# A change to a kernel

A Trainium2 kernel in raw Bass. Each change is traced through the code before it is run; then its result is given, and at the end why.

## The inputs

From the reference program:

~~~python
D_MODEL = 1024
BATCH = 1
SEQ = 128
DEPTH = 1
DEC_BATCH = 1
DEC_SEQ = 1024
PAST_LEN = 128
GRID_W = 64
ML_HEADS = 4
ML_DK = 128
ML_DV = 128
ML_WIDTH = ML_HEADS * ML_DV
HG_HEADS = 4
HG_DK = 128
HG_DV = 128
HG_WIDTH = HG_HEADS * HG_DV
AT_HEADS = 8
AT_KV_HEADS = 2
AT_GROUP = AT_HEADS // AT_KV_HEADS
AT_HD = 64
AT_WIDTH = AT_HEADS * AT_HD
N_BRANCH = 3
BRANCH_W = ML_WIDTH
FFN_HIDDEN = -(-8 * D_MODEL // (3 * 256)) * 256
CHUNK = 64
Q_BLOCK = 128
ROPE_THETA = 10000.0
EPS = 1e-6
IN_SIZES = (ML_HEADS * ML_DK, ML_HEADS * ML_DK, ML_WIDTH, ML_WIDTH, 2 * 2 * ML_HEADS,
            HG_HEADS * HG_DK, 2 * HG_HEADS * HG_DK, HG_WIDTH, HG_WIDTH,
            AT_HEADS * AT_HD, AT_KV_HEADS * AT_HD, AT_KV_HEADS * AT_HD, N_BRANCH * D_MODEL)
IN_COLS = 2 * ML_HEADS * ML_DK + 2 * ML_WIDTH + 4 * ML_HEADS + 3 * HG_HEADS * HG_DK + 2 * HG_WIDTH + (AT_HEADS + 2 * AT_KV_HEADS) * AT_HD + N_BRANCH * D_MODEL
~~~

The reference program's inputs, by name, type and shape:

~~~text
x_prompt: float32 [1, 128, 1024]
x_sample: float32 [1, 1024, 1024]
c: float32 [1, 1024]
cache_k: float32 [1, 1, 128, 2, 64]
cache_v: float32 [1, 1, 128, 2, 64]
state_ml_C: float32 [1, 1, 2, 4, 128, 128]
state_ml_n: float32 [1, 1, 2, 4, 128]
state_ml_m: float32 [1, 1, 2, 4]
state_hg_S: float32 [1, 1, 2, 4, 128, 128]
c_ctx: float32 [1024]
w_ada: float32 [1, 1024, 6144]
b_ada: float32 [1, 6144]
norm1_g: float32 [1, 1024]
norm2_g: float32 [1, 1024]
w_in: float32 [1, 1024, 8464]
ml_gate_b: float32 [1, 2, 2, 4]
ml_norm_g: float32 [1, 512]
hg_lb_logits: float32 [1, 2, 512]
hg_norm_g: float32 [1, 512]
q_norm_g: float32 [1, 64]
k_norm_g: float32 [1, 64]
w_branch: float32 [1, 3, 512, 1024]
w_out: float32 [1, 1024, 1024]
w_ffn_in: float32 [1, 1024, 5632]
w_ffn_out: float32 [1, 2816, 1024]
final_g: float32 [1024]
~~~

## The kernel

This version passes the check below. Parts that the changes do not touch are left out, as marked.

~~~python
from contextlib import ExitStack
import concourse.bass as bass
import numpy as np
from concourse import mybir
F32 = mybir.dt.float32
F32R = mybir.dt.float32r
I32 = mybir.dt.int32
BF16 = mybir.dt.bfloat16
ALU = mybir.AluOpType
ACT = mybir.ActivationFunctionType
AX = mybir.AxisListType
P = 128
D = 1024
KD = D // P
CTX, LAT = 128, 1024
T = CTX + LAT
NT = T // P
TH = T // 3
HT = T // 2
# ... lines 20 to 22 left out
AH, KV, HD = 8, 2, 64
# ... lines 24 to 30 left out
HALF = 256
UNIT = KD * HALF
NTB = 5
# ... lines 34 to 36 left out
FEAT = (0, 1, 2, 3, 4, 5, 6, 8)
NFQ = len(FEAT)
FILLED = (14, 18, 15, 19)
FILL_ALONE = 47
GR = 32 + 4
C_MV, C_MO, C_HI, C_HG, C_AQ, C_AK, C_AV, C_MG = 0, 512, 1024, 1536, 2048, 2560, 2688, 2816
R_MQ, R_MK, R_HQ, R_HF = 0, 4, 8, 12
HL = ((0, 0), (0, 1), (1, 0))
def three_passes(pe, out, lhs, rhs, first, last, onto=False):
    for n, (a, b) in enumerate(HL):
        mm = pe.matmul(out, lhs[a], rhs[b], start=first and n == 0, stop=last and n == 2, skip_group_check=onto)
    return mm
# ... lines 49 to 59 left out
    def sb(self, name, shape, dt=F32):
        return self.stack.enter_context(self.nc.sbuf_tensor(f"{self.tag}_{name}", shape, dt))
    def sem(self, name):
        handle = self.nc.alloc_semaphore(f"{self.tag}_{name}")
        self.sems.append(handle)
        return handle
    def block(self):
        return self.stack.enter_context(self.nc.Block())
class Chain:
    def __init__(self, eng, sem):
        self.eng, self.sem, self.n = eng, sem, 0
        self.i, self.per, self.base = None, 0, 0
    def __call__(self, ins):
        ins.then_inc(self.sem, 1)
        self.n += 1
        self.eng.wait_ge(self.sem, self.value())
        return self.n
    def value(self):
        return self.base + self.n if self.i is None else self.i * self.per + self.base + self.n
    def loop(self, i, per):
        self.base, self.n, self.i, self.per = self.base + self.n, 0, i, per
    def end(self, times):
        assert self.n == self.per, (self.n, self.per)
        self.base, self.n, self.i = self.base + self.per * times, 0, None
# ... lines 84 to 86 left out
        mm = pe.matmul(g.ps[r, bank, :], g.sc[:, k, :], w[:, k, :], start=k < 4, stop=k >= KD - 4)
# ... lines 88 to 90 left out
        mm = pe.matmul(cols[:, 8 * b + 2 * t:8 * b + 2 * t + 2], row[:, t * P:t * P + P], g.sel[:], start=True, stop=True)
    return mm
def columns(v, link, g, cols, n, done, lo=0, hi=KD):
# ... lines 94 to 96 left out
    wide = lambda x: x.unsqueeze(2).broadcast_to([P, hi - lo, 2])
    link(v.tensor_tensor(g.mcol[:, scale, :], cols[:, scale, :], wide(g.vcol[:, b0 + KD + lo:b0 + KD + hi]), ALU.add))
    link(v.tensor_scalar(g.mcol[:, scale, :], g.mcol[:, scale, :], 1.0, None, ALU.add))
    link(v.tensor_tensor(g.mod[:, 2 * n, lo:hi, :], g.mcol[:, scale, :], wide(g.vcol[:, 48 + 8 * n + lo:48 + 8 * n + hi]), ALU.mult))
    v.tensor_tensor(g.mod[:, 2 * n + 1, lo:hi, :], cols[:, shift, :], wide(g.vcol[:, b0 + lo:b0 + hi]), ALU.add).then_inc(done, 1)
def front(nc, g):
    io, ps = g.io, g.ps
    WL = 2 * P
    WK = WL + 16
    NR = 2
# ... lines 107 to 123 stand in the diff
        mg = ph.sb("mg", [P, NT, 2, GR])
        rows = ph.sb("rows", [80, P])
        sig = ph.sb("sig", [P, 16])
        ss, ms, rstd, half = (ph.sb(n, [P, NT]) for n in ("ss", "ms", "rstd", "half"))
        grow = g.grow
        bias, m0 = ph.sb("bias", [GR, 2]), ph.sb("m0", [GR, 1])
# ... lines 130 to 142 stand in the diff
        ident_done, sc_clear, sel_done, sc_done = (ph.sem(n) for n in ("ident_done", "sc_clear", "sel_done", "sc_done"))
        vcol_mm, vcol_done, sig_done, mod_done = (ph.sem(n) for n in ("vcol_mm", "vcol_done", "sig_done", "mod_done"))
        row_mm, row_done, col_mm = ph.sem("row_mm"), ph.sem("row_done"), ph.sem("col_mm")
        xs_done, turned, turn_ev, h_full, h_split = (ph.sem(n) for n in ("xs_done", "turned", "turn_ev", "h_full", "h_split"))
        raw_in = [ph.sem(f"raw_in{i}") for i in range(NR)]
        hi_done, lo_done, blk_done = ph.sem("hi_done"), ph.sem("lo_done"), ph.sem("blk_done")
        t_mm, t_ev, f_mm, f_ev = ph.sem("t_mm"), ph.sem("t_ev"), ph.sem("f_mm"), ph.sem("f_ev")
        t_out = [ph.sem(f"t_out{i}") for i in range(6)]
        f_out = [ph.sem(f"f_out{i}") for i in range(2)]
        dve, gin, cleared, kept, mg_done = (ph.sem(n) for n in ("dve", "gin", "cleared", "kept", "mg_done"))
        g_mm, g_taken, absd, lns, gout = (ph.sem(n) for n in ("g_mm", "g_taken", "absd", "lns", "gout"))
        row_a, row_u, row_ws, row_wk, row_m, ends = (ph.sem(n) for n in ("row_a", "row_u", "row_ws", "row_wk", "row_m", "ends"))
        ada_used, arow_done, turn_mm, sum_mm = (ph.sem(n) for n in ("ada_used", "arow_done", "turn_mm", "sum_mm"))
        col_done, sum_done, brow_in, grow_out = (ph.sem(n) for n in ("col_done", "sum_done", "brow_in", "grow_out"))
        VCOL, COLS, ROWS = ps[:, 7, 0:80], ps[:, 6, 0:32], (4, 5)
        TB = NTB + 1
        NB = TB + NFQ
        UW, UA = {}, {}
        BLOCKS = {3: (0, 1, 2), 4: (3, 4, 5), 5: (6, 7)}
        kinds = []
# ... lines 163 to 172 left out
        w_count = lambda u: kinds[:u + 1].count("w")
        a_count = lambda u: kinds[:u + 1].count("a")
        blk_width = lambda b: WK if b == 0 else 512
        def w_source(b, s):
            if b == 0:
                return io["w_tok_last"][:, s * 4 * WK:(s + 1) * 4 * WK]
            return io["w_tok"][2 * (b - 1) + s] if b < TB else io["w_feat"][b - TB]
        block = ph.block()
        @block.sync
# ... lines 182 to 188 stand in the diff
                sp.dma_start(raw[u % NR][:, 0:width], src).then_inc(raw_in[u % NR], 16)
            def weights(b):
                for s, u in enumerate(UW[b]):
                    load(u, w_source(b, s), 4 * blk_width(b))
            def put(n, x):
                for d in range(2):
                    sp.dma_start(g.gate_dram[:, 2 * n + d, :], x[32 * d:32 * d + HEADS, :]).then_inc(gout, 16)
            at = 0
            for src in (io["b_ada"], io["norm1_g"], io["norm2_g"], io["c_ctx"], io["c"]):
                n = src.shape[0] // P
                sp.dma_start(rows[at:at + n, :], src.rearrange("(r c) -> r c", c=P)).then_inc(rows_in, 16)
# ... lines 200 to 204 left out
            sp.dma_start(ada[0], io["w_ada"][ADA[0]]).then_inc(ada_in[0], 16)
            sp.dma_start(ada[1], io["w_ada"][ADA[1]]).then_inc(ada_in[1], 16)
            weights(0)
            sp.dma_start(ada[2], io["w_ada"][ADA[2]]).then_inc(ada_in[2], 16)
            sp.dma_start(xt[:, 5:NT, :], xs_src(5, 4)).then_inc(x_in[3], 16)
            sp.dma_start(ada[3], io["w_ada"][ADA[3]]).then_inc(ada_in[3], 16)
# ... lines 211 to 217 stand in the diff
                        lo = (2048, 5120)[q // 2] + 512 * (q % 2)
                        for r in range(2):
                            sp.dma_start(brow[32 * q + r:32 * q + r + 1, :], io["b_ada"][lo:lo + 512].rearrange("(a n) -> a n", a=1)).then_inc(brow_in, 16)
                weights(b)
# ... lines 222 to 228 stand in the diff
                    put(1, keep)
# ... lines 230 to 236 left out
                    with nc.allow_non_contiguous_dma(reason="a few small columns"):
# ... lines 238 to 249 stand in the diff
            gp.memset(half[:], -0.5).then_inc(pool, 1)
# ... lines 251 to 255 left out
            for n, (t0, nt) in enumerate(GROUPS):
# ... lines 257 to 260 left out
            gp.wait_ge(turned, 24)
            gp.memset(keep, 1.0).then_inc(kept, 1)
            gp.wait_ge(kept, 1)
            gp.memset(keep[0:HEADS, 0:T:P], 0.0).then_inc(kept, 1)
            gp.memset(keep[32:GR, P - 1:T:P], 0.0).then_inc(kept, 1)
        @block.tensor
        def _(pe):
            def turn(n):
# ... lines 269 to 272 left out
                if gi_ == 2:
                    bank = 4 + n % 2
# ... lines 275 to 278 left out
                else:
                    bank = n % 4
# ... lines 281 to 300 left out
            def tile(b, i):
# ... lines 302 to 304 left out
                bank = n % 6
# ... lines 306 to 375 left out
            pe.wait_ge(t_ev, 1)
# ... lines 377 to 380 left out
            for i in (7, 8):
                pe.wait_ge(t_ev, i - 5)
                for k in range(KD):
                    gate_step(2, k, (i,))
            pe.sem_inc(blk_done, 1)
# ... lines 386 to 392 left out
            for b in range(3, TB):
                for i in range(NT):
                    tile(b, i)
                    for h, a in enumerate(BLOCKS.get(b, ())):
                        if i == 2 * h:
                            product(a, 0)
# ... lines 399 to 418 stand in the diff
        def _(act):
# ... lines 420 to 423 left out
            def keep_turn(n):
                t0, nt = GROUPS[n // KD]
                act.wait_ge(turned, n + 1)
                act.activation(full[:, n % KD, t0 * P:(t0 + nt) * P], ps[:, n % 4, 0:nt * P], ACT.Copy).then_inc(turn_ev, 1)
            def modulate(n, k):
# ... lines 429 to 434 left out
                else:
                    act.wait_ge(turned, 2 * KD + k + 1)
# ... lines 437 to 439 left out
            def hi(b):
                width = 4 * blk_width(b)
                if b >= 2:
                    act.wait_ge(blk_done, b - 1)
                for s, u in enumerate(UW[b]):
                    act.wait_ge(raw_in[u % NR], 16 * (u // NR + 1))
                    act.activation(w[0][b % 2][:, width * s:width * s + width], raw[u % NR][:, 0:width], ACT.Copy).then_inc(hi_done, 1)
            FN = (ACT.Copy, ACT.Copy, ACT.Sigmoid, ACT.Copy, ACT.Silu, ACT.Copy)
            def put_tok(b, i):
                n = NT * b + i
                slot = n % 6
                bank = BANK0[i] if b == 0 else (n - NT) % 6
                width, col = (WL, 512 * NTB) if b == 0 else (512, 512 * b - 512)
                act.wait_ge(t_mm, n + 1)
                if n >= 6:
                    act.wait_ge(t_out[slot], 16 * (n // 6))
                if b == 0:
                    act.wait_ge(cleared, 1)
                    for d in range(2):
                        act.activation(mg[:, i, :, 32 * d:32 * d + HEADS],
                                       ps[:, bank, WL + 8 * d:WL + 8 * d + 8].rearrange("p (y h) -> p y h", y=2), ACT.Copy
                                       ).then_inc(mg_done, 1)
# ... lines 462 to 467 stand in the diff
                if i in (0, 1, 3):
# ... lines 469 to 472 left out
            hi(0)
# ... lines 474 to 494 left out
            hi(1)
            for i in range(3, NT):
                put_tok(0, i)
            for b in range(1, TB):
                if b not in BLOCKS:
# ... lines 500 to 531 stand in the diff
            def lo(b):
                width = 4 * blk_width(b)
                for s, u in enumerate(UW[b]):
                    at = slice(width * s, width * s + width)
                    v.wait_ge(hi_done, w_count(u))
                    v.tensor_tensor(w[1][b % 2][:, at], raw[u % NR][:, 0:width], w[0][b % 2][:, at].bitcast(F32),
                                    ALU.subtract).then_inc(lo_done, 1)
# ... lines 539 to 549 left out
            def copy_rows(a):
                v.wait_ge(ada_used, 2 * a + 2)
                if 1 <= a <= 4:
                    v.wait_ge(turn_mm, a)
                elif a:
                    v.wait_ge(sum_mm, a - 4)
                v.tensor_copy(arow, ps[:, 7, :]).then_inc(arow_done, 1)
            def rows_out(a):
                q = 32 * (a - 4)
                v.wait_ge(sum_mm, a - 3)
                v.wait_ge(brow_in, 128)
                v.tensor_tensor(grow[q:q + 2, :], ps[q:q + 2, 6, :], brow[q:q + 2, :], ALU.add).then_inc(sum_done, 1)
            def gates():
# ... lines 563 to 588 left out
                wide = lambda x: x[:].unsqueeze(2).broadcast_to([GR, NT, P])
# ... lines 590 to 631 left out
            for n in range(2):
                for k in range(KH, KD):
# ... lines 634 to 636 left out
            lo(1)
            lo(2)
# ... lines 639 to 658 stand in the diff
        with nc.sbuf_tensor("fill_rows", [98, 512], F32) as g.grow:
            pass
        third = sb("st2", [P, 512])
# ... lines 662 to 667 stand in the diff
        self.stage = [sb(f"st{i}", [P, TH])[:] for i in range(2)] + [third[:, 0:TH]]
        self.sems = []
        def sem(name):
            self.sems.append(nc.alloc_semaphore(f"fill_{name}"))
            return self.sems[-1]
        self.raw_in = [sem(f"raw_in{i}") for i in range(2)]
        self.out = [sem(f"out{i}") for i in range(3)]
        self.hi, self.lo, self.mm, self.ev = (sem(n) for n in ("hi", "lo", "mm", "ev"))
        self.g, self.rows, self.count = g, rows, len(rows)
        self.tiles = self.count + 2
        self.at = {"PE": 0, "ACT": 0, "DVE": 0, "SP": 0}
        self.pending = None
    def _next(self, who, n, most):
        lo = self.at[who]
        self.at[who] = min(lo + n, most)
        return range(lo, self.at[who])
    def bank(self, u):
        return 6 + u % 2 if u < FILL_ALONE else 7
    def load(self, sp, n):
        for j in self._next("SP", n, self.tiles):
            if j >= 2:
                sp.wait_ge(self.lo, j - 1)
            src = self.g.io["w_fill"][j].rearrange("p (k n) -> p k n", k=KD)
            sp.dma_start(self.raw[j % 2][:], src).then_inc(self.raw_in[j % 2], 16)
    def high(self, act, j):
        s = j % 2
        act.wait_ge(self.raw_in[s], 16 * (j // 2) + 16)
        if j >= 2:
            act.wait_ge(self.mm, 3 * (j - 2) + 3)
        act.activation(self.w[0][s][:], self.raw[s][:], ACT.Copy).then_inc(self.hi, 1)
# ... lines 698 to 727 left out
    def store(self, act, n):
        for u in self._next("ACT", n, 3 * self.count):
            j, t = u // 3, u % 3
            act.wait_ge(self.mm, u + 1)
            if j:
                act.wait_ge(self.out[t], 16 * j)
            act.activation(self.stage[t], self.g.ps[:, self.bank(u), 0:TH], ACT.Copy).then_inc(self.ev, 1)
            if self.pending is not None:
                self.put(act)
            self.pending = u
            if t == 2 and j + 3 < self.tiles:
                self.high(act, j + 2)
# ... lines 740 to 746 left out
def mlstm(nc, g):
    io, ps = g.io, g.ps
    V1 = DK + 1
    SC, TR, CA, CB, YT, CT = range(6)
    OUT = (4, 0, 4)
    with Phase(nc, "mls") as ph:
# ... lines 753 to 772 left out
        sem = {n: ph.sem(n) for n in ("const", "r6", "wsl", "mol", "mask", "misc", "cols", "dx", "wsx", "qw", "smm", "pw",
                                      "kt", "kw", "cmm", "st", "omm", "dve", "y", "sq", "ss", "ms", "rstd", "yn", "ytm",
                                      "yte", "yout", "cout")}
        fill = g.fill
# ... lines 777 to 779 left out
        def _(sp):
            gate = lambda h, lo, hi: g.gate_dram[h, lo:hi, :].rearrange("r t -> (r t)")
            def early(h):
# ... lines 783 to 785 left out
                feat = lambda r: g.feat_dram[(h + r) * P:(h + r) * P + P, :]
# ... lines 787 to 1065 left out
def hgrn(nc, g):
    io, ps = g.io, g.ps
    LEVELS = 8
    OUT = (4, 5, 6)
    with Phase(nc, "hgr") as ph:
        two = lambda name, shape: [ph.sb(f"{name}{s}", shape) for s in range(2)]
        g.first_y = [ph.sb(f"y{n}", [P, 4, TH], F32R) for n in ("hi", "lo")]
# ... lines 1073 to 1087 left out
        sem = {n: ph.sem(n) for n in ("const", "mask", "hfl", "gates", "ini", "lmm", "pc", "upd", "far", "diag", "ktm", "kte",
                                      "smm", "dve", "ynext", "ynext_hi", "omm", "sq", "ss", "ms", "rstd", "yn", "ytm", "yte", "yout", "cout", "st")}
        ph.sems.remove(sem["yout"])
        g.last_y = sem["yout"]
        fill = g.fill
# ... lines 1093 to 1099 left out
            def load(h):
                s = h % 2
                if h >= 2:
                    sp.wait_ge(sem["yout"], 16 * (h - 1))
                tok = lambda c: g.tok_dram[:, h * P + c:h * P + c + P].rearrange("(t p) v -> p t v", p=P)
                for dst, src in ((q[s][:], g.feat_dram[(h + R_HQ) * P:(h + R_HQ) * P + P, :]),
                                 (va[s][:], tok(C_HI)), (hg[s][:], tok(C_HG)),
                                 (s0[s][:, 0, :], io["hg_s0"][0, h * P:h * P + P, :]),
                                 (s0[s][:, 1, :], io["hg_s0"][1, h * P:h * P + P, :]),
                                 (gn[s][:], io["hg_g"][h * P:h * P + P, :])):
                    sp.dma_start(dst, src).then_inc(loaded[s], 16)
# ... lines 1111 to 1424 left out
    io, ps = g.io, g.ps
# ... lines 1426 to 1430 left out
    fill = g.fill
    with Phase(nc, "att") as ph:
        ph.sems += fill.sems + [g.last_y]
        kt = [ph.sb(f"kt{n}", [P, KV, NK * P], F32R) for n in ("hi", "lo")]
# ... lines 1435 to 1450 left out
        u1, u2 = ph.sb("u1", [P, AH, HD // 2]), ph.sb("u2", [P, AH, HD // 2])
# ... lines 1452 to 1465 left out
        sem = {n: ph.sem(n) for n in names.split()}
# ... lines 1467 to 1484 left out
                sp.dma_start(kn[:].rearrange("p t h d -> p t (h d)"), tok(C_AK, KV * HD)).then_inc(sem["load"], 16)
# ... lines 1486 to 1649 left out
                        pe.wait_ge(sem["part"], 2 * i + 2)
                    else:
                        pe.wait_ge(sem["part"], 2 * i + 3)
# ... lines 1653 to 1670 left out
            pe.wait_ge(sem["part"], 1)
# ... lines 1672 to 1692 left out
            def store(units):
                for u in units:
                    act.wait_ge(sem["b0mm"], u + 1)
                    if u >= STAGES:
                        act.wait_ge(sem[f"b0out{u % STAGES}"], 16 * (u // STAGES))
                    act.activation(b0st[u % STAGES][:], ps[:, 6 + u % 2, 0:TH], ACT.Copy).then_inc(sem["b0ev"], 1)
                    if u:
                        put(u - 1)
# ... lines 1701 to 1800 left out
            v.wait_ge(sem["load"], 64)
# ... lines 1802 to 1863 left out
            split(0, sem["part"])
            split(1, sem["part"])
# ... lines 1866 to 1905 left out
                        split(kv, sem["part"])
# ... lines 1907 to 1924 left out
def branch_tile(pe, ps, t, ws, y, banks=None, thirds=range(3)):
# ... lines 1926 to 1932 left out
Q = ((0, 5), (5, 9))
QS_ = tuple(slice(64 * lo, 64 * hi) for lo, hi in Q)
def tail(nc, g):
    io, ps = g.io, g.ps
    KB, NB = 4, 3
    KH = KD // 2
    BL = 512
    with Phase(nc, "tail") as ph:
        wide = g.zb[:, 0:8 * T].rearrange("p (k t) -> p k t", t=T)
        wide_f = g.zf[:, 0:8 * T].rearrange("p (k t) -> p k t", t=T)
        ys = [None, g.ys0[:], wide]
        spare, spare_f = g.ys0[:].rearrange("p k t -> p (k t)"), g.yf[:].rearrange("p t d -> p (t d)")
        raw = [g.wraw[:, UNIT * s:UNIT * s + UNIT] for s in range(2)]
# ... lines 1946 to 1950 left out
        part = [g.xf[:, 4 + i, :] for i in range(2)]
# ... lines 1952 to 1960 left out
        LOW, HIGH = slice(0, KH), slice(KH, KD)
        PLACE = {"b11": (0, LOW, 0), "t1": (0, LOW, 1), "b21": (0, HIGH, 0), "b22": (0, HIGH, 1),
                 "t2": (1, LOW, 1), "t3": (1, HIGH, 0), "t4": (1, HIGH, 1)}
        ORDER = ("b11", "t2", "b21", "t3", "t1", "t4", "b22")
        LATER = ("t2", "b21", "t3", "t1", "t4", "b22")
# ... lines 1966 to 1971 left out
        high = {n: x.rearrange("p (k v n) -> p k v n", k=KH, n=64) for n, x in zip(LATER, blocks)}
        high["b11"] = halves(wide, LOW, 0)
        EARLY, LATE_W = (0, 1, 3, 4), (2, 5, 6)
        slot = {n: freer[:, 5 * D + D * i:6 * D + D * i] for i, n in enumerate(EARLY)}
# ... lines 1976 to 1979 left out
        sums = [g.zf[:, 8 * T + BL * n:8 * T + BL * n + BL] for n in range(4)]
        block_of = lambda x, n: x[:, BL * n:BL * n + BL]
        A11, A12, A21, A22 = range(4)
        SUM = {1: 1, 3: 2, 4: 0, 6: 3}
        PLAIN = {0: A11, 2: A12, 5: A22}
        u1 = [free[:, 1088:1408], free[:, 1408:1664]]
        gs = [free[:, 1664:1984], free[:, 3712:3968]]
        u2 = [free[:, 3136:3456], free[:, 3456:3712]]
        s4_first = free[:, 3456:3968]
        stage = [[free[:, 0:HT], free[:, 2048:2048 + HT]], [free[:, 3968:3968 + HT], g.hole[:, 0:HT]]]
        s1_buf, s2_buf, s4_buf = free[:, 576:1088], free[:, 2624:3136], free[:, 4544:5056]
        BANK = {0: (2, 0), 1: (3, 1), 2: (2, 0), 3: (6, 4), 4: (7, 5), 5: (6, 4), 6: (7, 5)}
        CONTINUES = (2, 5, 6)
# ... lines 1993 to 2012 left out
        CX = 8
# ... lines 2014 to 2042 left out
        pool, rstd_done, xs_done, turned = (ph.sem(n) for n in ("pool", "rstd_done", "xs_done", "turned"))
        scaled, h_full, b_hi, b_lo, t_sum = (ph.sem(n) for n in ("scaled", "h_full", "b_hi", "b_lo", "t_sum"))
        wo_used, t_hi, t_lo = (ph.sem(n) for n in ("wo_used", "t_hi", "t_lo"))
        f_in = [ph.sem(f"f_in{n}") for n in range(2)]
        f_hi, f_lo, f_sum, s4_done = (ph.sem(n) for n in ("f_hi", "f_lo", "f_sum", "s4_done"))
        mm, kept, gate_done, up_done = (ph.sem(n) for n in ("mm", "kept", "gate_done", "up_done"))
# ... lines 2049 to 2155 left out
            def operand(u):
                n, p = divmod(u, NP)
                at, k = PRODUCTS[n][0], k_in[u % 4]
                if u >= 4:
                    sp.wait_ge(k_lo, 2 * u - 6)
                if n < 2:
                    if p == NP - 1:
                        sp.wait_ge(a_out[n], 32 * NP)
                    r = (NP * (3, 5)[n] + p) * P
                    sp.dma_start(raw_operand(u)[:, 0, :], g.a_dram[r:r + P, 0:64]).then_inc(k, 16)
                lo = 1 if n < 2 else 2
                r = (NP * at + p) * P
                sp.dma_start(raw_operand(u)[:, lo:, :], in_units(g.a_dram[r:r + P, 64 * lo - 64:HT])).then_inc(k, 16)
# ... lines 2169 to 2332 left out
            def keep(j, q, at):
                act.wait_ge(mm, at)
                act.activation(u1[q], ps[:, BANK[0][q], 0:width(q)], ACT.Copy).then_inc(kept, 1)
# ... lines 2336 to 2567 left out
                v.tensor_tensor(at("t1"), x[:, LOW, 64:P], x[:, LOW, 0:64], ALU.subtract).then_inc(t_sum, 1)
                v.tensor_tensor(at("t3"), at("b22"), x[:, LOW, 64:P], ALU.subtract).then_inc(t_sum, 1)
                v.wait_ge(t_sum, 4 * i + 1)
                v.tensor_tensor(at("t2"), at("b22"), at("t1"), ALU.subtract).then_inc(t_sum, 1)
                v.wait_ge(t_sum, 4 * i + 3)
                v.tensor_tensor(at("t4"), at("b21"), at("t2"), ALU.subtract).then_inc(t_sum, 1)
            def b11_lo(i):
                v.wait_ge(b_hi, i + 1)
                v.tensor_tensor(low["b11"][:, :, i, :], hm[i % 2][:, LOW, 0:64], high["b11"][:, :, i, :].bitcast(F32),
                                ALU.subtract).then_inc(b_lo, 1)
# ... lines 2578 to 2595 left out
            def first_sum(j, q, at):
                v.wait_ge(mm, at)
                v.wait_ge(kept, 2 * j + q + 1)
                v.tensor_tensor(u1[q], u1[q], ps[:, BANK[1][q], 0:width(q)], ALU.add).then_inc(u1_done, 1)
            def second_sum(j, q, at):
                v.wait_ge(mm, at)
                v.wait_ge(u1_done, 2 * j + q + 1)
                v.tensor_tensor(u2[q], u1[q], ps[:, BANK[3][q], 0:width(q)], ALU.add).then_inc(u2_done, 1)
# ... lines 2604 to 2829 left out
        def _(pe):
# ... lines 2831 to 2887 left out
            FREED = {0: gate_done, 1: u1_done, 3: x_done, 4: c_done}
            READY = {2: kept, 5: u2_done, 6: v_done}
# ... lines 2890 to 2963 left out
def build(nc, io, outs):
    with ExitStack() as stack:
# ... lines 2966 to 2970 left out
        g.feat_dram = dram("feat_dram", [10 * HALF, T])
        g.bg_dram = dram("bg_dram", [NBG * HALF, T])
        g.gate_dram = dram("gate_dram", [HEADS, 10, T])
        g.decay_dram = dram("decay_dram", [HEADS, 2, NT])
        g.y_dram = dram("y_dram", [3 * 4 * P, T])
# ... lines 2976 to 2981 stand in the diff
        g.mod = sb("mod", [P, 4, KD, 2])
# ... lines 2983 to 2986 left out
        def operand(hs, name):
            return [hs.enter_context(nc.sbuf_tensor(f"{name}_{n}", [P, KD, T], F32R)) for n in ("hi", "lo")]
        with ExitStack() as hs:
            with nc.sbuf_tensor("hx", [P, 2 * KD * T], F32) as g.hx:
# ... lines 2991 to 2996 left out
        with nc.sbuf_tensor("yf", [P, NT, D], F32) as g.yf:
            pass
        g.ys0 = sb("ys0", [P, KD, T], F32R)
        with nc.sbuf_tensor("wtf", [P, 4, UNIT], F32) as g.wtf:
# ... lines 3001 to 3003 left out
        with nc.sbuf_tensor("wraw", [P, 2 * UNIT], F32) as g.wraw:
# ... lines 3005 to 3007 left out
        with nc.sbuf_tensor("merged", [P, KD, T], F32) as g.merged:
            pass
        g.mergedr = sb("mergedr", [P, KD * T], F32R)
        with nc.sbuf_tensor("xf", [P, KD, T], F32) as g.xf:
            pass
        g.xb = sb("xb", [P, KD, T], F32R)
        with nc.sbuf_tensor("zf", [P, 9 * T + D], F32) as g.zf:
# ... lines 3015 to 3017 left out
def units(a, width):
    k, n = a.shape
    return np.ascontiguousarray(a.reshape(k // P, P, n // width, width).transpose(2, 1, 0, 3)
                                .reshape(n // width, P, k // P * width))
def lay_out(i):
    w_in = np.asarray(i["w_in"])[0]
    o = {}
    at = {}
    pos = 0
    for name, n in (("mq", 512), ("mk", 512), ("mv", 512), ("mo", 512), ("mg", 16), ("hq", 512), ("hf", 1024),
                    ("hi", 512), ("hg", 512), ("aq", 512), ("ak", 128), ("av", 128), ("bg", 3072)):
        at[name] = w_in[:, pos:pos + n]
        pos += n
    aq = at["aq"].reshape(D, KV, AH // KV, HD).transpose(0, 2, 1, 3).reshape(D, AH * HD)
    tok = np.concatenate([at["mv"], at["mo"], at["hi"], at["hg"], aq], axis=1)
    wt = tok.reshape(2, 4, P, NTB, 512).transpose(3, 0, 2, 1, 4).reshape(2 * NTB, P, UNIT)
    last = np.concatenate([at["ak"], at["av"], at["mg"]], axis=1)
# ... lines 3035 to 3041 stand in the diff
    wa = np.concatenate([wa[:, 0:2], wa[:, 3:5], wa[:, 2:3], wa[:, 5:6]], axis=1).reshape(D, 6 * D)
    o["w_ada"] = units(wa, 512).reshape(12, P, KD, 512)
# ... lines 3044 to 3085 left out
def kernel(**inputs):
# ... lines 3087 to 3090 left out
    io = {name[3:]: nc.dram_tensor(name, a.shape, mybir.dt.from_np(a.dtype), kind="ExternalInput").ap()
# ... lines 3092 to 3101 left out
~~~

## The check

Each version is built for the chip and then run in the instruction-level simulator with its race detector on. The run must end, and the outputs must be finite and agree with the reference within bounds. A version can fail by a data race, a semaphore race, a deadlock, NaN or inf, wrong values, a read of memory that it has not written, or a refusal by the build. The simulator fills memory that was never written with NaN and refuses most reads of bytes that still belong to an earlier tile.

## Change 1, to the kernel above

~~~diff
--- before.py
+++ after.py
@@ -107,17 +107,17 @@
     GROUPS = ((0, 1), (1, 4), (5, 4))
     fill, xt = g.fill, g.xt
     with Phase(nc, "prj") as ph:
-        fst = [ph.sb(f"fst{i}", [P, T]) for i in range(2)]
+        both = ph.sb("fst", [P, 2 * T])
+        fst = [both[:, T * i:T * i + T] for i in range(2)]
         gi, gf, cum, m, keep = (g.scratch[0:GR, n * T:n * T + T] for n in range(5))
         arow = g.scratch[:, 5 * T:5 * T + 512]
         brow = g.scratch[0:98, 5 * T + 512:5 * T + 1024]
         raw = [ph.sb(f"raw{i}", [P, UNIT]) for i in range(NR)]
-        w, late = [[], []], []
-        for n in range(2):
-            w[n].append(ph.sb(f"w{('hi', 'lo')[n]}0", [P, KD * 512], F32R))
-            with nc.sbuf_tensor(f"prj_ada{n}", [P, KD * 512], F32) as block_ada:
-                late.append(block_ada)
-            w[n].append(ph.sb(f"w{('hi', 'lo')[n]}1", [P, KD * 512], F32R))
+        with nc.sbuf_tensor("prj_wf", [P, 16 * D], F32) as wide_f:
+            pass
+        wide = ph.sb("w", [P, 16 * D], F32R)
+        w = [[wide[:, 8 * D * i + 4 * D * n:8 * D * i + 4 * D * n + 4 * D] for i in range(2)] for n in range(2)]
+        late = [wide_f[:, 8 * D + 4 * D * n:8 * D + 4 * D * n + 4 * D] for n in range(2)]
         stage = ph.sb("tst", [P, 6 * 512])
         tst = [stage[:, 512 * i:512 * i + 512] for i in range(6)]
         junk = stage[:, 1024:2048]
@@ -130,13 +130,43 @@
         mp, ue, dec = (ph.sb(n, [GR, NT]) for n in ("mp", "ue", "dec"))
         ctx_m = ph.sb("ctx_m", [GR, 1])
         ADA = (0, 2, 1, 3)
-        ada = [x.rearrange("p (k n) -> p k n", k=KD) for x in (g.hx[:, 0:4096], g.hx[:, 4096:8192], late[0][:], late[1][:])]
+        ada = [x.rearrange("p (k n) -> p k n", k=KD) for x in (g.hx[:, 0:4096], g.hx[:, 4096:8192], late[0], late[1])]
         KH = KD // 2
         SPLITS = ([(0, k) for k in range(KH)] + [(1, k) for k in range(KH)] + [(2, 0)]
                   + [(0, k) for k in range(KH, KD)] + [(1, k) for k in range(KH, KD)] + [(2, k) for k in range(1, KD)])
         nth = lambda n, k: SPLITS.index((n, k)) + 1
         BANK0 = (0, 1, 2, 3, 7, 6, 0, 1, 2)
         full = g.hx[:, KD * T:2 * KD * T].rearrange("p (k t) -> p k t", k=KD)
+        TS = KH * HT
+        BL = 512
+        LOW, HIGH = slice(0, KH), slice(KH, KD)
+        rows_k = lambda x: x.rearrange("p (k n) -> p k n", n=HT)
+        part = lambda ks, a: [x[:, ks, HT * a:HT * a + HT] for x in g.h]
+        raw_t = {"t1": rows_k(both[:, 0:TS]), "t2": rows_k(g.scratch[:, 0:TS]), "t3": rows_k(wide_f[:, 0:TS]),
+                 "t4": rows_k(wide_f[:, 2 * TS:3 * TS])}
+        low_t = {"t2": rows_k(g.scratchr[:, 0:TS]), "t3": rows_k(wide[:, 0:TS]), "t4": rows_k(wide[:, 2 * TS:3 * TS])}
+        high_t = {"t2": rows_k(g.scratchr[:, TS:2 * TS]), "t3": rows_k(wide[:, TS:2 * TS])}
+        high_4 = [rows_k(wide[:, 3 * TS:3 * TS + 2 * HT]), rows_k(g.scratchr[:, 2 * TS:2 * TS + 2 * HT])]
+        ORDER = ("b11", "t2", "b21", "t3", "t1", "t4", "b22")
+        PLAIN_H = {"b11": part(LOW, 0), "b21": part(HIGH, 0), "b22": part(HIGH, 1), "t1": part(LOW, 1)}
+        def token_rows(name, k):
+            if name in PLAIN_H:
+                return [x[:, k, :] for x in PLAIN_H[name]]
+            return [high_4[k // 2][:, k % 2, :] if name == "t4" else high_t[name][:, k, :], low_t[name][:, k, :]]
+        Q = ((0, 320), (320, HT))
+        BANK = {0: (2, 0), 1: (3, 1), 2: (2, 0), 3: (6, 4), 4: (7, 5), 5: (6, 4), 6: (7, 5)}
+        CONTINUES = (2, 5, 6)
+        SUM, PLAIN = {1: 1, 3: 2, 4: 0, 6: 3}, {0: 0, 2: 1, 5: 3}
+        slot = [[wide[:, 8 * D + D * n + BL * s:8 * D + D * n + BL * s + BL] for s in range(2)] for n in range(7)]
+        sums = [wide_f[:, 15 * D + BL * n:15 * D + BL * n + BL] for n in range(2)]
+        sums += [g.scratch[:, 5 * T + BL * n:5 * T + BL * n + BL] for n in range(2)]
+        u1, u2 = ([stage[:, HT * n + lo:HT * n + hi] for lo, hi in Q] for n in range(2))
+        LF = NFQ - 1
+        summed_at = lambda f, n: 4 * f + {0: 1, 1: 3, 2: 3, 3: 4}[SUM[n]]
+        at_mm = lambda f, n, q: 14 * f + 2 * n + q + 1
+        t_raw, t_hi, t_lo, kept_out, kept_in = (ph.sem(n) for n in ("t_raw", "t_hi", "t_lo", "kept_out", "kept_in"))
+        x_hi, x_lo, x_sum, x_mm, x_kept = (ph.sem(n) for n in ("x_hi", "x_lo", "x_sum", "x_mm", "x_kept"))
+        x_u1, x_u2, c11, c22, c21, c12 = (ph.sem(n) for n in ("x_u1", "x_u2", "c11", "c22", "c21", "c12"))
         rows_in, pool, squared, rstd_done = ph.sem("rows_in"), ph.sem("pool"), ph.sem("squared"), ph.sem("rstd_done")
         x_in = [ph.sem(f"x_in{i}") for i in range(4)]
         ada_in = [ph.sem(f"ada_in{i}") for i in range(4)]
@@ -182,7 +212,9 @@
         def _(sp):
             def load(u, src, width):
                 if u >= NR:
-                    if kinds[u - NR] == "w":
+                    if u - NR >= UW[TB][0]:
+                        sp.wait_ge(x_lo, 7 * (u - NR - UW[TB][0]) + 7)
+                    elif kinds[u - NR] == "w":
                         sp.wait_ge(lo_done, w_count(u - NR))
                     else:
                         sp.wait_ge(ada_used, a_count(u - NR))
@@ -211,7 +243,7 @@
             sp.dma_start(bias[:], io["ml_gate_b"]).then_inc(gin, 16)
             with nc.allow_non_contiguous_dma(reason="one column"):
                 sp.dma_start(m0[:], io["ml_m0"]).then_inc(gin, 16)
-            for b in range(1, NB):
+            for b in range(1, TB):
                 if b == 3:
                     sp.wait_ge(turned, 24)
                     for q in range(4):
@@ -222,7 +254,9 @@
                 for a in BLOCKS.get(b, ()):
                     for s, u in enumerate(UA[a]):
                         load(u, io["w_ada"][4 + a][:, 4 * s:4 * s + 4, :].rearrange("p k n -> p (k n)"), UNIT)
-                if b == 5:
+                if b == 4:
+                    for n in range(2):
+                        sp.dma_start(g.part_dram[n], part(LOW, 1)[n]).then_inc(kept_out, 16)
                     sp.wait_ge(row_u, 1)
                     put(0, gf)
                     sp.wait_ge(row_ws, 1)
@@ -238,12 +272,35 @@
                         for d in range(2):
                             sp.dma_start(g.decay_dram[:, d, :], dec[32 * d:32 * d + HEADS, :]).then_inc(gout, 16)
                             sp.dma_start(g.outs["ml_m"][:, d:d + 1], ctx_m[32 * d:32 * d + HEADS, :]).then_inc(gout, 16)
+            for f in range(2):
+                weights(TB + f)
             sp.wait_ge(sum_done, 4)
             for q in range(4):
                 sp.dma_start(g.gate_rows[:, 512 * q:512 * q + 512], grow[32 * q:32 * q + 2, :]).then_inc(grow_out, 16)
+            def store(f, c):
+                r = FEAT[f] * HALF + c * P
+                sp.dma_start(g.feat_dram[r:r + P, :], fst[c]).then_inc(f_out[c], 16)
+            for f in range(NFQ):
+                if f + 2 < NFQ:
+                    weights(TB + f + 2)
+                if f == LF:
+                    sp.wait_ge(x_mm, at_mm(f, 1, 1))
+                    fill.load(sp, 2)
+                    sp.wait_ge(x_mm, at_mm(f, 4, 1))
+                    for n in range(2):
+                        sp.dma_start(part(LOW, 1)[n], g.part_dram[n]).then_inc(kept_in, 16)
+                sp.wait_ge(c22, 2 * f + 2)
+                sp.wait_ge(c21, 2 * f + 2)
+                store(f, 1)
+                sp.wait_ge(c11, 2 * f + 2)
+                sp.wait_ge(c12, 2 * f + 2)
+                store(f, 0)
             sp.wait_ge(gout, 16 * 14)
             sp.wait_ge(grow_out, 64)
-            fill.load(sp, 4)
+            fill.load(sp, 2)
+            sp.wait_ge(kept_in, 32)
+            for c in range(2):
+                sp.wait_ge(f_out[c], 16 * NFQ)
         @block.gpsimd
         def _(gp):
             gp.memset(g.ident[:], 0.0).then_inc(pool, 1)
@@ -399,20 +456,29 @@
                             product(a, 1)
                         if i == 2 * h + 1:
                             gather(a)
-            for b in range(TB, NB):
-                f = b - TB
-                pe.wait_ge(lo_done, w_count(UW[b][-1]))
-                if f == 0:
-                    pe.wait_ge(t_ev, NT * TB)
-                for c in range(2):
-                    if f:
-                        pe.wait_ge(f_ev, 2 * f + c - 1)
-                    for t in range(3):
-                        for k in range(KD):
-                            mm = three_passes(pe, ps[:, 3 * c + t, 0:TH], [x[b % 2][:, k * HALF + c * P:k * HALF + c * P + P] for x in w],
-                                              [x[:, k, t * TH:t * TH + TH] for x in g.h], k == 0, k == KD - 1)
-                    mm.then_inc(f_mm, 1)
-                pe.sem_inc(blk_done, 1)
+            READY = {2: x_kept, 5: x_u2, 6: c22}
+            FREED = {0: c11, 1: x_u1, 3: c21, 4: c12}
+            SPLIT = {"t2": 1, "t3": 2, "t4": 3, "t1": 4}
+            for f in range(NFQ):
+                for n, name in enumerate(ORDER):
+                    pe.wait_ge(x_lo, 7 * f + n + 1)
+                    if f == 0 and name in SPLIT:
+                        pe.wait_ge(t_lo, SPLIT[name])
+                    if f == 0 and n == 0:
+                        pe.wait_ge(t_ev, NT * TB)
+                    if f == 0 and n == 3:
+                        pe.wait_ge(sum_done, 4)
+                    for q, (lo_, hi_) in enumerate(Q):
+                        if n in READY:
+                            pe.wait_ge(READY[n], 2 * f + q + 1)
+                        elif f:
+                            pe.wait_ge(FREED[n], 2 * f + q - 1)
+                        for k in range(KH):
+                            mm = three_passes(pe, ps[:, BANK[n][q], 0:hi_ - lo_], [x[:, k * P:k * P + P] for x in slot[n]],
+                                              [x[:, lo_:hi_] for x in token_rows(name, k)],
+                                              k == 0 and n not in CONTINUES, k == KH - 1, n in CONTINUES)
+                        mm.then_inc(x_mm, 1)
+            pe.wait_ge(c21, 2 * NFQ)
             pe.wait_ge(sum_done, 4)
             fill.multiply(pe, 1)
         @block.scalar
@@ -462,6 +528,18 @@
                 act.activation(tst[slot][:, 0:width], ps[:, bank, 0:width], FN[b]).then_inc(t_ev, 1)
                 act.wait_ge(t_ev, n + 1)
                 act.dma_start(g.tok_dram[i * P:(i + 1) * P, col:col + width], tst[slot][:, 0:width]).then_inc(t_out[slot], 16)
+            def high_of(name):
+                if name == "t1":
+                    act.wait_ge(t_raw, 3)
+                    act.wait_ge(kept_out, 32)
+                    act.activation(PLAIN_H["t1"][0], raw_t["t1"], ACT.Copy).then_inc(t_hi, 1)
+                    return
+                act.wait_ge(t_raw, {"t2": 5, "t3": 8, "t4": 11}[name])
+                if name == "t4":
+                    act.activation(high_4[0], raw_t["t4"][:, 0:2, :], ACT.Copy)
+                    act.activation(high_4[1], raw_t["t4"][:, 2:4, :], ACT.Copy).then_inc(t_hi, 1)
+                else:
+                    act.activation(high_t[name], raw_t[name], ACT.Copy).then_inc(t_hi, 1)
             act.wait_ge(vcol_done, 1)
             act.activation(sig[:], g.vcol[:, 64:80], ACT.Sigmoid).then_inc(sig_done, 1)
             for i in range(5):
@@ -500,32 +578,62 @@
                     hi(b + 1)
                 for i in range(NT):
                     put_tok(b, i)
-                    if b in BLOCKS and i == 4:
+                    if b in BLOCKS and i == 4 and b + 1 < TB:
                         hi(b + 1)
+                    if b == TB - 1 and i in (3, 6, 8):
+                        high_of(("t2", "t3", "t4")[(i - 2) // 2 if i < 8 else 2])
                     if b == 1 and i == 7:
                         act.wait_ge(absd, 1)
                         act.activation(cum, cum, ACT.Exp, scale=-1.0).then_inc(lns, 1)
                         act.wait_ge(lns, 1)
                         act.activation(cum, cum, ACT.Ln, bias=1.0).then_inc(lns, 1)
-            for b in range(TB, NB):
-                f = b - TB
-                if b + 1 < NB:
-                    hi(b + 1)
-                else:
-                    fill.high(act, 0)
-                    fill.high(act, 1)
-                for c in range(2):
-                    act.wait_ge(f_mm, 2 * f + c + 1)
-                    if f:
-                        act.wait_ge(f_out[c], 16 * f)
-                    act.activation(fst[c][:].rearrange("p (a n) -> p a n", a=3), ps[:, 3 * c:3 * c + 3, 0:TH], ACT.Copy).then_inc(f_ev, 1)
-                    act.wait_ge(f_ev, 2 * f + c + 1)
-                    r = FEAT[f] * HALF + c * P
-                    act.dma_start(g.feat_dram[r:r + P, :], fst[c][:]).then_inc(f_out[c], 16)
+            def operand(n):
+                return raw[UW[TB + n][0] % NR]
+            def block_hi(f, n):
+                src = operand(f)[:, BL * PLAIN[n]:BL * PLAIN[n] + BL] if n in PLAIN else sums[SUM[n]]
+                if n in SUM:
+                    act.wait_ge(x_sum, summed_at(f, n))
+                act.activation(slot[n][0], src, ACT.Copy).then_inc(x_hi, 1)
+            def raw_ready(f):
+                u = UW[TB + f][0]
+                act.wait_ge(raw_in[u % NR], 16 * (u // NR + 1))
+            def keep(f, q):
+                act.wait_ge(x_mm, at_mm(f, 0, q))
+                act.activation(u1[q], ps[:, BANK[0][q], 0:Q[q][1] - Q[q][0]], ACT.Copy).then_inc(x_kept, 1)
+            act.wait_ge(blk_done, TB)
+            raw_ready(0)
+            for n in range(3):
+                block_hi(0, n)
+            high_of("t1")
             for s in range(6):
                 act.wait_ge(t_out[s], 16 * 9)
-            for s in f_out:
-                act.wait_ge(s, 16 * NFQ)
+            for q in range(2):
+                keep(0, q)
+            for n in range(3, 7):
+                block_hi(0, n)
+            for f in range(NFQ):
+                if f:
+                    act.wait_ge(x_mm, 14 * f)
+                    block_hi(f, 6)
+                    act.wait_ge(c12, 2 * f)
+                    for q in range(2):
+                        keep(f, q)
+                if f < LF:
+                    raw_ready(f + 1)
+                for n in range(6):
+                    if n == 2:
+                        if f:
+                            act.wait_ge(f_out[0], 16 * f)
+                        for q, (lo_, hi_) in enumerate(Q):
+                            act.wait_ge(x_mm, at_mm(f, 2, q))
+                            act.activation(fst[0][:, lo_:hi_], ps[:, BANK[2][q], 0:hi_ - lo_], ACT.Copy).then_inc(c11, 1)
+                    if f < LF:
+                        act.wait_ge(x_mm, at_mm(f, n, 1))
+                        block_hi(f + 1, n)
+            fill.high(act, 0)
+            fill.high(act, 1)
+            for s in range(6):
+                act.wait_ge(t_out[s], 16 * 9)
         @block.vector
         def _(v):
             link = Chain(v, dve)
@@ -639,20 +747,129 @@
             v.wait_ge(gin, 32)
             gates()
             lo(3)
-            for b in range(3, NB):
-                for a in BLOCKS.get(b, ()):
+            for b in (3, 4):
+                for a in BLOCKS[b]:
                     copy_rows(a)
                     if a == 3:
                         v.wait_ge(turn_mm, 4)
                         columns(v, link, g, COLS, 1, col_done)
-                if b + 1 < NB:
-                    lo(b + 1)
+                lo(b + 1)
+                for a in BLOCKS[b]:
+                    if a >= 4:
+                        rows_out(a)
+            plain = lambda x: x.bitcast(F32)
+            counted = Chain(v, t_raw)
+            def difference(name, a, b, more=()):
+                to = raw_t[name]
+                counted(v.tensor_tensor(to, a, b, ALU.subtract))
+                for x, op in more:
+                    counted(v.tensor_tensor(to, to, x, op))
+            b11, b21, b22, b12 = ([plain(x) for x in PLAIN_H[n]] for n in ("b11", "b21", "b22", "t1"))
+            def low_of(name, at):
+                v.wait_ge(t_hi, at)
+                if name == "t4":
+                    v.tensor_tensor(low_t[name][:, 0:2, :], raw_t[name][:, 0:2, :], plain(high_4[0]), ALU.subtract)
+                    v.tensor_tensor(low_t[name][:, 2:4, :], raw_t[name][:, 2:4, :], plain(high_4[1]), ALU.subtract).then_inc(t_lo, 1)
+                else:
+                    hi_, lo_ = PLAIN_H["t1"] if name == "t1" else (high_t[name], low_t[name])
+                    v.tensor_tensor(lo_, raw_t[name], plain(hi_), ALU.subtract).then_inc(t_lo, 1)
+            v.wait_ge(turned, 24)
+            difference("t1", b12[0], b11[0], ((b12[1], ALU.add), (b11[1], ALU.subtract)))
+            v.wait_ge(gout, 16 * 14)
+            copy_rows(6)
+            difference("t2", b22[0], raw_t["t1"], ((b22[1], ALU.add),))
+            v.wait_ge(blk_done, TB - 1)
+            low_of("t2", 1)
+            copy_rows(7)
+            difference("t3", b22[0], b12[0], ((b22[1], ALU.add), (b12[1], ALU.subtract)))
+            for n, to in enumerate((raw_t["t4"],)):
+                counted(v.tensor_tensor(to, b21[0], plain(high_t["t2"]), ALU.subtract))
+                counted(v.tensor_tensor(to, to, plain(low_t["t2"]), ALU.subtract))
+                counted(v.tensor_tensor(to, to, b21[1], ALU.add))
+            rows_out(6)
+            rows_out(7)
+            low_of("t3", 2)
+            low_of("t4", 3)
+            def operand(f):
+                return raw[UW[TB + f][0] % NR]
+            def block_of(f, n):
+                return operand(f)[:, BL * n:BL * n + BL]
+            def raw_ready(f):
+                u = UW[TB + f][0]
+                v.wait_ge(raw_in[u % NR], 16 * (u // NR + 1))
+            def weight_sum(f, n):
+                if n == 0:
+                    v.tensor_tensor(sums[0], block_of(f, 2), block_of(f, 3), ALU.add).then_inc(x_sum, 1)
+                if n == 1:
+                    v.tensor_tensor(sums[2], block_of(f, 0), block_of(f, 2), ALU.subtract)
+                    v.wait_ge(x_sum, 4 * f + 1)
+                    v.tensor_tensor(sums[1], sums[0], block_of(f, 0), ALU.subtract).then_inc(x_sum, 2)
+                if n == 2:
+                    v.wait_ge(x_sum, 4 * f + 3)
+                    v.tensor_tensor(sums[3], block_of(f, 1), sums[1], ALU.subtract).then_inc(x_sum, 1)
+            def block_lo(f, n):
+                v.wait_ge(x_hi, 7 * f + n + 1)
+                src = block_of(f, PLAIN[n]) if n in PLAIN else sums[SUM[n]]
+                v.tensor_tensor(slot[n][1], src, plain(slot[n][0]), ALU.subtract).then_inc(x_lo, 1)
+            def bank(n, q):
+                return ps[:, BANK[n][q], 0:Q[q][1] - Q[q][0]]
+            def first_sum(f, q):
+                v.wait_ge(x_mm, at_mm(f, 1, q))
+                v.wait_ge(x_kept, 2 * f + q + 1)
+                v.tensor_tensor(u1[q], u1[q], bank(1, q), ALU.add).then_inc(x_u1, 1)
+            def second_sum(f, q):
+                v.wait_ge(x_mm, at_mm(f, 3, q))
+                v.wait_ge(x_u1, 2 * f + q + 1)
+                v.tensor_tensor(u2[q], u1[q], bank(3, q), ALU.add).then_inc(x_u2, 1)
+            def result(f, q, n, c, a, x, sem):
+                v.wait_ge(x_mm, at_mm(f, n, q))
+                lo_, hi_ = Q[q]
+                v.tensor_tensor(fst[c][:, HT * a + lo_:HT * a + hi_], x[q], bank(n, q), ALU.add).then_inc(sem, 1)
+            v.wait_ge(blk_done, TB)
+            raw_ready(0)
+            weight_sum(0, 0)
+            block_lo(0, 0)
+            weight_sum(0, 1)
+            weight_sum(0, 2)
+            block_lo(0, 1)
+            block_lo(0, 2)
+            low_of("t1", 4)
+            for n in range(3, 7):
+                block_lo(0, n)
+            for f in range(NFQ):
+                if f:
+                    block_lo(f, 6)
+                more = f < LF
+                if more:
+                    raw_ready(f + 1)
+                    for n in range(3):
+                        weight_sum(f + 1, n)
+                for q in range(2):
+                    first_sum(f, q)
+                    if more:
+                        block_lo(f + 1, q)
+                for q in range(2):
+                    second_sum(f, q)
+                    if more:
+                        block_lo(f + 1, 2 + q)
+                v.wait_ge(x_u2, 2 * f + 2)
+                if f:
+                    v.wait_ge(f_out[1], 16 * f)
+                result(f, 0, 4, 1, 1, u2, c22)
+                result(f, 1, 4, 1, 1, u2, c22)
+                if more:
+                    block_lo(f + 1, 4)
+                result(f, 0, 5, 1, 0, u1, c21)
+                result(f, 1, 5, 1, 0, u1, c21)
+                if more:
+                    block_lo(f + 1, 5)
                 else:
                     fill.low(v, 0)
                     fill.low(v, 1)
-                for a in BLOCKS.get(b, ()):
-                    if a >= 4:
-                        rows_out(a)
+                if f:
+                    v.wait_ge(f_out[0], 16 * f)
+                result(f, 0, 6, 0, 1, u1, c12)
+                result(f, 1, 6, 0, 1, u1, c12)
 class Fill:
     def __init__(self, nc, hs, g, rows):
         sb = lambda name, shape, dt=F32: hs.enter_context(nc.sbuf_tensor(f"fill_{name}", shape, dt))
@@ -662,6 +879,8 @@
         with nc.sbuf_tensor("fill_xt", [P, NT, D], F32) as g.xt:
             pass
         with nc.sbuf_tensor("fill_scratch", [P, 6 * KD * P + 2 * TH], F32) as g.scratch:
+            pass
+        with nc.sbuf_tensor("fill_scratchr", [P, 6 * KD * P + 2 * TH], F32R) as g.scratchr:
             pass
         self.raw = [sb(f"raw{i}", [P, KD, P]) for i in range(2)]
         self.w = [[sb(f"w{n}{i}", [P, KD, P], F32R) for i in range(2)] for n in ("hi", "lo")]
@@ -2976,6 +3195,7 @@
         g.x1_dram = dram("x1_dram", [T, D])
         g.b0_dram = dram("b0_dram", [KD * P, T])
         g.a_dram = dram("a_dram", [7 * NP * P, HT])
+        g.part_dram = nc.dram_tensor("part_dram", [2, P, KD // 2, HT], F32R).ap()
         sb = lambda n, s, d=F32: stack.enter_context(nc.sbuf_tensor(n, s, d))
         g.ps = stack.enter_context(nc.psum_tensor("ps", [P, 8, 512], F32))
         g.ident = sb("ident", [P, P])
@@ -3035,7 +3255,8 @@
     feat = np.concatenate([at["mq"], at["mk"], at["hq"], at["hf"]], axis=1)
     o["w_tok"] = np.ascontiguousarray(wt)
     o["w_tok_last"] = units(last, TLAST)[0]
-    o["w_feat"] = units(feat, HALF)[list(FEAT)]
+    wq = units(feat, HALF)[list(FEAT)].reshape(NFQ, P, 2, KD // 2, 2, P)
+    o["w_feat"] = wq.transpose(0, 1, 4, 2, 3, 5).reshape(NFQ, P, UNIT)
     wb = np.asarray(i["w_branch"])[0]
     o["w_fill"] = np.concatenate([units(feat, P)[list(FILLED)], units(at["bg"], P), units(wb[0], HALF)[0:2]])
     wa = np.asarray(i["w_ada"])[0].reshape(D, 6, D)
~~~

### Trace

1. The hunks in order.
 - `fst0/fst1` become slices of `both` [P, 2304]. The four `w` buffers become `wide` [P, 16384], aliased by `wide_f`.
 - New names: `raw_t`, `high_t`, `low_t`, `high_4`, `slot`, `sums`, `u1`, `u2`, and the semaphores `t_*`, `x_*`, `c11`..`c12`, `kept_*`.
 - SP: loads reuse raw on `x_lo`, gate stores move to b == 4, `part_dram` is saved and restored, and feature stores move here.
 - PE: seven half-size products per feature block, on banks 0-7.
 - ACT: `high_of`, `block_hi`, `keep` and the c11 copy.
 - DVE: token differences, weight sums, low parts and results.
 - `Fill` gains `scratchr`, `build` gains `part_dram`, and `w_feat` is re-laid.

2. Layout, with TS = 4*576 = 2304. In `wide`, t3 raw/low sits at 0:2304, t3 high at 2304:4608, t4 raw/low at 4608:6912 and `high_4[0]` at 6912:8064. All of it is below 8D = 8192, so it lies in the even-block weight half. Slots run 8192:15360 and `sums[0:2]` 15360:16384. In scratch, t2 takes 0:4608, `high_4[1]` 4608:5760, and `sums[2:4]` 5760:6784 of 6912. Nothing overlaps.

3. Do the differences overwrite live data? t2 follows `v.wait_ge(gout, 16 * 14)`. Five puts give 10 DMAs, and decay and ml_m give 4, so every gate store has landed. t3 and t4 follow `v.wait_ge(blk_done, TB - 1)` and `copy_rows(7)`, when blocks 0 to 4 are through and block 5 uses the upper half. `sums[2:4]` cover `arow`, whose last user is waited for by `rows_out(7)`, and `brow`, last read by `rows_out(7)` itself, with DVE's waits on `x_sum` ahead of the write of `sums[3]`. The timing closes.

4. `t_raw` counts: t1 makes 3, t2 makes 5, t3 makes 8, t4 makes 11. These equal ACT's waits 3, 5, 8, 11, and each `counted` call waits on its own increment.

5. Which high parts does ACT make? The line is `if b == TB - 1 and i in (3, 6, 8): high_of(("t2", "t3", "t4")[(i - 2) // 2 if i < 8 else 2])`. At i = 3: 1 // 2 = 0, "t2". At i = 6: 4 // 2 = 2, "t4". At i = 8: 2, "t4". `high_of("t3")` is never called; only "t1" is called elsewhere. So `act.activation(high_t["t3"], ...)` never runs.

6. Does that hang? At i = 6 ACT waits t_raw 11. DVE reaches 11 after `low_of("t2", 1)` (t_hi 1, from i = 3), `copy_rows(7)`, then t3 and t4, with no wait on t3's high part between. The PE product and gather of a = 7 are issued by tile i = 3, ahead of what ACT waits for at i = 6. So t_hi becomes 2 at i = 6, 3 at i = 8 and 4 with t1. `low_of("t3", 2)`, `low_of("t4", 3)` and `low_of("t1", 4)` all pass. No hang arises.

7. Is there a race or an unwritten read? DVE reads `high_t["t3"]` = wide[2304:4608]. Those bytes were last written as block 4's weights, high at 2304:4096 and low at 4096:4608, through the same `wide`. `hi_done` and `blk_done` order these, so the bytes are initialised and finite. The second t4 copy rewrites the same values before `low_of("t4", 3)` alters the raw bytes in place. This closes as neither a race nor NaN.

8. What value results? `low_t["t3"]` = raw t3 - stale weights. High plus low still sums to t3, but the low part is now nearly all of t3 rather than a small remainder, and it is written as F32R. `HL = ((0, 0), (0, 1), (1, 0))` multiplies the low token part by the high weight part only, so low weight × t3 is lost as well. Product n = 3 for every f falls to about single-pass F32R accuracy. It enters `u2` and the continued banks 6/4, so it reaches c22 and c21: rows 128..255 of each of the eight feature blocks. The Trainium skill does not give F32R's mantissa width, but the hi/lo scheme throughout the kernel exists because one pass loses bits.

9. Remaining arithmetic. `w_feat` blocks come out A11, A12, A21, A22. S1 = A21+A22, S2 = S1-A11, S3 = A11-A21, S4 = A12-S2. The pairings S2·t2, S3·t3, S1·t1, A22·t4, S4·b22 with t4 = b21-t2 give the right four quarters.

10. PSUM for f = 0, 1, 7. Product 2 continues on banks 2/0 after `x_kept`, 5 on 6/4 after `x_u2`, 6 on 7/5 after `c22`. At f = 1, product 0 waits c11 ≥ 1 and 2, and 3 and 4 wait c21 and c12 likewise. The PSUM page asks that different engines be kept off one bank and quadrant at once; these waits do that. `sum_done` 4 precedes the first use of bank 6.

11. Does the c11 copy overwrite raw t1 in `both` before `low_of("t1", 4)` reads it? `block_hi(1, 1)` first waits x_sum 7, which DVE raises only after `low_of("t1", 4)`. At f = 7, `f_out` 16*7 guards the store. Closed.

12. Slots and raw: `block_hi(f+1, n)` waits `at_mm(f, n, 1)`, and `block_lo` follows through `x_hi`. The load of f+2 waits x_lo 7f+7. At f = 0 that is 7, raised by block_lo(0, 6) before the f loop, so no cycle.

13. The fill at f = 7: raw at 0:2048 covers only low t2, free after product 1. Fill's low weights at 4096:6144 cover `high_4[1]`; `fill.low` stands after product 5's result. `part_dram` is restored after product 4 and waited for by `kept_in` 32. These close.

14. Weighing: one fault stands, the index expression that skips t3's high half. It is certain on every schedule, raises no error and leaves finite numbers. It costs accuracy rather than gross value, so the tolerance, which is not printed, is the only doubt. The kernel's use of three passes suggests a bound that single-pass accuracy misses. The forecast is wrong values.

Verdict before the run: it gives wrong values (chance of passing: 30 in 100).

### Result

The version was refused by the build.

~~~text
ValueError: only gpsimd can initiate dmas that cast (dtypes that differ, or float32r to float32r), but attempted to cast in_=AP(tensor=SBTensorHandle(name='h_hi', shape=VecI64([128, 8, 1152]), dtype=dt.float32r, base_partition=0, manual_sbuf_range=None, manual_base_name=None, donated_from=None), offset=576, ap=[[9216, 128], [1152, 4], [1, 576]], const_val=None, runtime_checks=(), dep_tracking_offset=None) to out=AP(tensor=DRamTensorHandle(name='part_dram', shape=VecI64([2, 128, 4, 576]), dtype=dt.float32r, base_partition=0, manual_sbuf_range=None, manual_base_name=None, donated_from=None), offset=0, ap=[[2304, 128], [576, 4], [1, 576]], const_val=None, runtime_checks=(), dep_tracking_offset=None)
  line 3315, in kernel: build(nc, io, outs)
  line 3214, in build: front(nc, g)
  line 211, in front: @block.sync
  line 259, in _: sp.dma_start(g.part_dram[n], part(LOW, 1)[n]).then_inc(kept_out, 16)
~~~

## Trying a fix

The message names `sp.dma_start(g.part_dram[n], part(LOW, 1)[n])`: source `h_hi` and destination `part_dram` are both float32r, and such a pair counts as a cast, which only gpsimd may start. The change declared `part_dram` as `F32R`. The restore on `kept_in` has the same pair and would be refused next. A repair that keeps `sp` as issuer can move the same bits as F32 on both sides. The save can read through `bitcast(F32)`. The restore likely lands in the same bytes through `g.hx`, whose size equals both halves of `g.h`; a Copy on ACT then writes them as F32R, as every other operand is written, so no matmul operand is left with a plain F32 writer. Step 5's finding is a second fault: `high_of("t3")` never runs, because the index gives 2 at i = 6. It is mended too.

~~~diff
--- before.py
+++ after.py
@@ -143,4 +143,5 @@
         rows_k = lambda x: x.rearrange("p (k n) -> p k n", n=HT)
         part = lambda ks, a: [x[:, ks, HT * a:HT * a + HT] for x in g.h]
+        back_f = [g.hx[:, KD * T * n:KD * T * n + KD * T].rearrange("p (k t) -> p k t", k=KD)[:, LOW, HT:T] for n in range(2)]
         raw_t = {"t1": rows_k(both[:, 0:TS]), "t2": rows_k(g.scratch[:, 0:TS]), "t3": rows_k(wide_f[:, 0:TS]),
                  "t4": rows_k(wide_f[:, 2 * TS:3 * TS])}
@@ -257,5 +258,5 @@
                 if b == 4:
                     for n in range(2):
-                        sp.dma_start(g.part_dram[n], part(LOW, 1)[n]).then_inc(kept_out, 16)
+                        sp.dma_start(g.part_dram[n], part(LOW, 1)[n].bitcast(F32)).then_inc(kept_out, 16)
                     sp.wait_ge(row_u, 1)
                     put(0, gf)
@@ -289,5 +290,5 @@
                     sp.wait_ge(x_mm, at_mm(f, 4, 1))
                     for n in range(2):
-                        sp.dma_start(part(LOW, 1)[n], g.part_dram[n]).then_inc(kept_in, 16)
+                        sp.dma_start(back_f[n], g.part_dram[n]).then_inc(kept_in, 16)
                 sp.wait_ge(c22, 2 * f + 2)
                 sp.wait_ge(c21, 2 * f + 2)
@@ -582,5 +583,5 @@
                         hi(b + 1)
                     if b == TB - 1 and i in (3, 6, 8):
-                        high_of(("t2", "t3", "t4")[(i - 2) // 2 if i < 8 else 2])
+                        high_of(("t2", "t3", "t4")[(3, 6, 8).index(i)])
                     if b == 1 and i == 7:
                         act.wait_ge(absd, 1)
@@ -633,4 +634,8 @@
             fill.high(act, 0)
             fill.high(act, 1)
+            act.wait_ge(kept_in, 32)
+            for n in range(2):
+                act.activation(part(LOW, 1)[n], back_f[n], ACT.Copy).then_inc(t_hi, 1)
+            act.wait_ge(t_hi, 6)
             for s in range(6):
                 act.wait_ge(t_out[s], 16 * 9)
@@ -3196,5 +3201,5 @@
         g.b0_dram = dram("b0_dram", [KD * P, T])
         g.a_dram = dram("a_dram", [7 * NP * P, HT])
-        g.part_dram = nc.dram_tensor("part_dram", [2, P, KD // 2, HT], F32R).ap()
+        g.part_dram = nc.dram_tensor("part_dram", [2, P, KD // 2, HT], F32).ap()
         sb = lambda n, s, d=F32: stack.enter_context(nc.sbuf_tensor(n, s, d))
         g.ps = stack.enter_context(nc.psum_tensor("ps", [P, 8, 512], F32))
~~~

Both transfers now have F32 on each side, so the refusal goes. The values were rounded to F32R before the save, so the Copy leaves them as they are. `t_hi` runs 1 to 4 for the token parts, then 5 and 6, and nobody earlier waits above 4. The new risks are the unprinted placement of `g.h` under `g.hx`, and any race or deadlock in the large change that the build refusal has hidden so far. A pass is somewhat likelier than not. Chance of passing: 57 in 100.

The patched version failed with a data race.

~~~text
RaceCondition: Single-core race (core 0)
WRITE(prj_wf) without proper synchronization with prior op READ(prj_wf) which is DVE instruction #156, but this WRITE is only synchronized with DVE instructions through #151.
Prior Instruction I-4496 : DVE TensorTensor wait:S[prj_x_hi]>=5 out=[dt.float32r@prj_w_set+12800:[[16384, 128], [1, 512]]] in=[dt.float32@prj_wf_set+15360:[[16384, 128], [1, 512]], dt.float32@prj_w_set+12288:[[16384, 128], [1, 512]]] op=AluOpType.subtract  update:S[prj_x_lo]++1
Current Instruction I-4502 : DVE TensorTensor wait:S[prj_raw_in1]>=240 out=[dt.float32@prj_wf_set+15360:[[16384, 128], [1, 512]]] in=[dt.float32@prj_raw1_set+1024:[[2048, 128], [1, 512]], dt.float32@prj_raw1_set+1536:[[2048, 128], [1, 512]]] op=AluOpType.add  update:S[prj_x_sum]++1
Prior Instruction Traceback:
  File 
~~~

### A second try, on top of the first

The build now accepts the kernel, so the refusal is gone and a race it hid shows. The prior instruction is `block_lo(0, 4)`: it reads `sums[0]` at `prj_wf` 15360 and the high part at 12288, and writes 12800, which is slot 4. The current one is `weight_sum(1, 0)`, which rewrites `sums[0]`. Both run on DVE, but its only wait in between is `raw_ready(1)`, on a DMA; earlier waits reach #151, not #156. `block_lo(f, 6)` waits `x_hi`, which says nothing of DVE's own recent reads. The same gap stands for every f, and for `sums[2]`, whose write in `weight_sum` precedes that branch's wait. One wait for `x_lo` at `7 * f + 7`, after `block_lo(f, 6)` and before the sums of f + 1, covers all seven reads. The traceback is cut.

~~~diff
--- before.py
+++ after.py
@@ -847,4 +847,5 @@
                 more = f < LF
                 if more:
+                    v.wait_ge(x_lo, 7 * f + 7)
                     raw_ready(f + 1)
                     for n in range(3):
~~~

At that point DVE has issued exactly 7f + 7 increments of `x_lo`, so the wait needs nothing from another engine and cannot deadlock. Later same-engine pairs are covered by `x_kept`, `x_u1`, `x_u2`, `x_sum` or the `x_hi` chain through PE. What remains open is code that this run had not reached: the feature loop, the restore through `g.hx` and the hand-over to the fill. Those waits close on paper, so a pass is likelier than not. Chance of passing: 66 in 100.

The patched version passed the check.

The check passes, so no refusal or race remains that it can see; the patched version was not run on a chip. The two tries together cure the refusal and the race. No run tested the ACT copies or the index line alone, and the place of `g.h` under `g.hx` was a guess at left-out lines. "its only wait in between" is false: `block_lo(0, 5)` and `block_lo(0, 6)` wait on `x_hi`. "for every f" excludes f = 7, which forms no sums. For `sums[2]` the gap is at f = 0 only: later, DVE has already waited on `x_mm` for product 6 of the round before, which PE starts after a `c22` that DVE raises behind `block_lo(f, 3)`. The feature loop had been reached, since the racing `weight_sum(1, 0)` stands in its first round. For `sums[0]` alone a wait for 7f + 5 would do.

## Why change 1 failed

The rule is in the Trainium skill's DMA page: casting during a DMA is for GpSimd only, and a float32r source is read as float32, so a float32r destination always casts. Equal dtypes therefore do not make a plain copy. `part_dram` and its two transfers came with the change. The refusal came at `n = 0` of the save, before anything after it was built. No conversion was wanted, so float32 views only park the bytes and bring them back.

The race rests on a second rule: an instruction that rewrites bytes has to be ordered after the earlier instruction that reads them, also on one engine. The Vector engine page says that the DRAIN between two instructions is no data-visibility fence; the check likewise takes the order of two Vector instructions from a wait or an explicit drain, not from issue order. That page's measured cases are reads after a write, while this is a write after a read with two Vector instructions between them, so that a chip would go wrong here is not shown. `sums` and the slots came with the change, and the wait on ACT's `x_hi` came before each `block_lo` read, so it could not show that read to be finished. The `x_hi` waits of `block_lo(0, 5)` and `block_lo(0, 6)` come after the read of `block_lo(0, 4)`, but they count copies that ACT makes without waiting for that read.

On a chip. The build refuses this version, so no program exists and nothing reaches a chip.

The trace in hindsight. No step tested whether the DMAs are legal. Step 1 notes "`part_dram` is saved and restored", and step 13 closes on "`part_dram` is restored after product 4 and waited for by `kept_in` 32. These close." That checked ordering only. The printed `F32R` in the `part_dram` declaration, `F32R` in `operand(hs, name)` and `sp` as issuer, set against the DMA page's cast rule, showed the refusal.

Step 14's "one fault stands" is therefore false. Step 12 follows the slots and the raw buffers but not the reuse of `sums` from one feature block to the next; the first try's run showed a race there, which the added wait on `x_lo` closed. The indexing fault of step 5 is real in the code: `(6 - 2) // 2` is 2. It was mended before any run reached its effect on the values, so step 8's loss of accuracy was never measured, and its verdict of wrong values was not tested.

To carry over. When a change adds a DMA that spills or restores a float32r buffer, check both operand dtypes against the issuing engine: float32r to float32r counts as a cast, which only GpSimd may issue, while float32 views on both sides make it a plain copy. For each buffer reused from one round to the next, also find the wait that shows its last reader finished, even when reader and writer share an engine.
